# A change to a kernel

A Trainium2 kernel in raw Bass. Each change is traced through the code before it is run; then its result is given, and at the end why.

## The inputs

From the reference program:

~~~python
D_MODEL = 1024
BATCH = 1
SEQ = 256
DEPTH = 1
M_HEADS = 4
M_HEAD_DIM = D_MODEL // (2 * M_HEADS)
M_CHUNK = 64
CONV_W = 4
A_HEADS = 8
A_KV_GROUPS = 2
A_HPG = A_HEADS // A_KV_GROUPS
A_HEAD_DIM = D_MODEL // (2 * A_HEADS)
CMP_BLOCK = 32
CMP_STRIDE = 16
SEL_BLOCK = 64
SEL_TOP_N = 16
WINDOW = 512
Q_BLOCK = 128
FORCED_BONUS = 1e3
NUM_BUCKETS = 32
MAX_DISTANCE = 128
N_EXPERTS = 32
TOP_K = 4
D_EXPERT = D_MODEL
SWIGLU_LIMIT = 7.0
SWIGLU_ALPHA = 1.702
EXPERT_ROWS = 128
EPS = 1e-6
D_MIX = M_HEADS * M_HEAD_DIM + A_HEADS * A_HEAD_DIM
SPLIT_SIZES = (
    M_HEADS * M_HEAD_DIM,
    M_HEADS * M_HEAD_DIM,
    M_HEADS * M_HEAD_DIM,
    M_HEADS * M_HEAD_DIM,
    M_HEADS,
    M_HEADS,
    A_HEADS * A_HEAD_DIM,
    A_KV_GROUPS * A_HEAD_DIM,
    A_KV_GROUPS * A_HEAD_DIM,
    A_KV_GROUPS * A_HEAD_DIM,
    A_KV_GROUPS * A_HEAD_DIM,
    A_KV_GROUPS * A_HEAD_DIM,
    A_KV_GROUPS * A_HEAD_DIM,
    A_HEADS * 3,
)
D_IN = sum(SPLIT_SIZES)
IDX_DIM = 64
def setup_inputs(seed=0):
    out = dict(first_inputs(seed))
    for name, value in second_inputs(seed + 1).items():
        if name != "x":
            out[name + "_2"] = value
    return out
def setup_inputs(seed=0):
    import zlib
    import numpy as np
    out = dict(_drawn_inputs(seed))
    spreads = {}
    factors = {'g_post_ffn': 4.075,
     'pos_cmp_k': 200.0,
     'b_router': 4.311,
     'b_up': 8.0,
     'b_down': 8.0,
     'ada_b_2': 8.0,
     'q_norm_g_2': 8.0,
     'k_norm_g_2': 8.0,
     'idx_k_ln_g_2': 83.279,
     'idx_k_ln_b_2': 200.0,
     'conv_b_2': 8.0,
     'd_skip_2': 5.772,
     'ssm_norm_g_2': 3.676,
     'a_log_2': 29.384}
    for name, (base, spread) in spreads.items():
        noise = np.random.default_rng([zlib.crc32(name.encode()), seed]).standard_normal(out[name].shape)
        drawn = base * np.exp(spread * noise) if base else spread * noise
        out[name] = jnp.asarray(drawn.astype(out[name].dtype))
    for name, factor in factors.items():
        out[name] = (out[name] * factor).astype(out[name].dtype)
    return out
~~~

## The kernel

This version passes the check below. Parts that the changes do not touch are left out, as marked.

~~~python
import itertools
import math
from contextlib import ExitStack, nullcontext
import numpy as np
import concourse.bass as bass
from concourse import mybir
F32 = mybir.dt.float32
F32R = mybir.dt.float32r
BF16 = mybir.dt.bfloat16
I32 = mybir.dt.int32
ALU = mybir.AluOpType
ACT = mybir.ActivationFunctionType
AX = mybir.AxisListType
P = 128
SEQ = 256
TT = SEQ // P
D = 1024
KT = D // P
EPS = 1e-6
# ... lines 20 to 28 left out
QH, KVH, HD = 8, 2, 128
IH, ID = 4, 64
KEEP = min(256, SEQ // 4)
ROT, IROT = HD // 4, ID // 4
THETA = 500000.0
SH, SP, SG, SN = 32, 64, 4, 128
# ... lines 35 to 69 left out
    for at, rot in ((C_FREQ, ROT), (C_FREQ + ROT // 2, IROT)):
# ... lines 71 to 91 left out
    for name, (at, n) in rows.items():
# ... lines 93 to 112 left out
P_Q, P_K, P_V, P_ZA, P_QI, P_KI, P_WI, P_ZS, P_XBC, P_DT, P_G = (
# ... lines 114 to 117 left out
UNITS2 = sum((halves("w_in_2", 0, c) for c in (P_Q, P_Q + 512, P_K)), [])
UNITS2 += [("w_in_2", 0, [(0, P_QI, 256)]), ("w_in_2", 0, [(0, P_QI + 256, 68), (68, P_DT, 32)])]
U_ZA = len(UNITS2)
UNITS2 += halves("w_in_2", 0, P_ZA)
U_XBC = len(UNITS2)
UNITS2 += sum((halves("w_in_2", 0, P_XBC + 512 * n) for n in range(6)), [])
UNITS2 += halves("w_in_2", 0, P_ZA + 512)
U_ZS = len(UNITS2)
UNITS2 += sum((halves("w_in_2", 0, c) for pair in Z_G for c in pair), [])
U_ATT = len(UNITS2)
UNITS2 += halves("w_branch_att_2", 0, 0) + halves("w_branch_att_2", 0, 512)
U_SSM = len(UNITS2)
UNITS2 += [("w_branch_ssm_2", 0, [(0, P * c, P)]) for c in range(KT)]
U_OUT = len(UNITS2)
UNITS2 += halves("w_out_2", 0, 0) + halves("w_out_2", 0, 512)
PLAIN = {0, 1, U_ZA - 1} | set(range(U_XBC, U_ZS - 2)) | {U_ATT, U_ATT + 1}
SPLIT = {u: s for s, u in enumerate(u for u in range(len(UNITS2)) if u not in PLAIN)}
SPLIT_UNIT = list(SPLIT)
RAWS, STAGES = 3, 3
BC = {"q_norm_g_2": (0, HD), "k_norm_g_2": (HD, HD), "idx_k_ln_g_2": (2 * HD, ID), "idx_k_ln_b_2": (2 * HD + ID, ID),
      "dt_bias_2": (2 * HD + 2 * ID, SH), "a_log_2": (2 * HD + 2 * ID + SH, SH), "d_skip_2": (2 * HD + 2 * ID + 2 * SH, SH)}
# ... lines 139 to 146 left out
    def link(self, eng, ins):
        self.n += 1
        ins.then_inc(self.order, 1)
        eng.wait_ge(self.order, self.n)
    def done(self, eng, ins, sem):
        n = self.counts.get(sem.name, 0) + 1
        self.counts[sem.name] = n
        ins.then_inc(sem, 1)
        eng.wait_ge(sem, n)
def two_layers(nc, A, cst_in, c32_in, out):
    with ExitStack() as ctx:
        sems = {}
        def sb(name, shape, dt=F32, at=ctx):
            return at.enter_context(nc.sbuf_tensor(name, shape, dt))
        def sm(name):
            if name not in sems:
                sems[name] = nc.alloc_semaphore(name)
            return sems[name]
# ... lines 165 to 167 left out
        ps = ctx.enter_context(nc.psum_tensor("ps", [P, 8, 512], F32))
# ... lines 169 to 192 left out
        V = Steps(sm("dve_order"))
        S = Steps(sm("act_order"))
# ... lines 195 to 212 left out
        def load_unit(sp, u):
# ... lines 214 to 218 left out
            name, row, parts = UNITS2[u]
            for at, c0, w in parts:
                tall = U_SSM <= u < U_OUT
# ... lines 222 to 226 left out
        def unit_there(eng, u):
            eng.wait_ge(sm(f"u_in{u % RAWS}"), 16 * sum(len(UNITS2[v][2]) for v in range(u % RAWS, u + 1, RAWS)))
        def unit_width(u):
            return sum(w for _, _, w in UNITS2[u][2])
# ... lines 231 to 270 left out
        def norm_squares(act, src, sq, tiles, after=None):
            for i, k in enumerate(tiles):
                if after:
                    act.wait_ge(sm(after[0]), after[1] + i + 1)
                S.done(act, act.activation(sq[:, k, :], src[:, k, :], ACT.Square), sm("sq_ready"))
# ... lines 276 to 280 left out
        def norm_rstd(dve, bank, after):
            dve.wait_ge(*after)
            V.done(dve, dve.tensor_scalar(rstd[:], ps[:, bank, 0:SEQ], 1.0 / D, EPS, ALU.mult, ALU.add), sm("mean_square"))
            dve.wait_ge(sm("rms_ready"), V.counts["mean_square"])
            V.link(dve, dve.reciprocal(rstd[:], rstd[:]))
        def norm_root(act, nth):
            act.wait_ge(sm("mean_square"), nth)
            S.done(act, act.activation(rstd[:], rstd[:], ACT.Sqrt), sm("rms_ready"))
# ... lines 289 to 348 left out
        with nc.Block() as block:
# ... lines 350 to 355 left out
            def _(pool):
# ... lines 357 to 359 left out
                for par in range(2):
                    at = slice(64 * par, 64 * par + 64)
# ... lines 362 to 373 left out
            def _(act):
# ... lines 375 to 407 left out
                def take(i):
                    name, h = HALVES1[i]
                    if h:
                        act.wait_ge(sm("slab_used"), N_OF["in", name] + 1)
                    else:
                        act.wait_ge(sm("in_half"), i // 2 + 1)
                    src = ps[:, i % 2, :]
                    if name in ("v", "tok"):
                        dst, src = (vm[:, h, :], src) if name == "v" else (tokz[:, h, :], src[:, 0:288])
                    else:
                        src = src.rearrange("p (j t) -> p j t", j=2)
                        dst = {"q": zc[:, 2 * h:2 * h + 2, 3:], "k": zc[:, 2 * h:2 * h + 2, 3:], "o": oT[:, 2 * h:2 * h + 2, :],
                               "qa": qaT[:, 2 * h:2 * h + 2, :], "kv": kc4[:, 2 * h:2 * h + 2, :]}[name]
                    S.done(act, act.activation(dst, src, ACT.Sigmoid if name == "o" else ACT.Copy), sm("in_taken"))
# ... lines 422 to 430 left out
                def exps(u):
# ... lines 432 to 434 left out
                    for sl in range(AH):
                        ins = act.activation(L[:, sl, :], L[:, sl, :], ACT.Exp, bias=nmax[:, b, t, sl:sl + 1],
                                             accum_out=esum[:, b, t, sl:sl + 1])
# ... lines 438 to 449 left out
                take(0)
                take(1)
                take(2)
                swap(kvx, 0, "kvx_in")
                table_copy(0)
                take(3)
                swap(ksw, 2, "ksw_in")
                table_copy(1)
                take(4)
                take(5)
# ... lines 460 to 465 left out
                take(6)
# ... lines 467 to 476 left out
                take(7)
# ... lines 478 to 482 left out
                take(8)
                mod_row_copy(act, N_OF["mod", 7], 7, 4, 2)
                take(9)
# ... lines 486 to 492 left out
                take(10)
# ... lines 494 to 496 left out
                take(11)
                turned(3, 0, 2)
                mod_row_copy(act, N_OF["mod", 10], 10, 4, 2)
                take(12)
# ... lines 501 to 505 left out
                take(13)
                turned(4, 2, 4)
            @block.tensor
            def _(pe):
# ... lines 510 to 535 left out
                def scores(u):
                    b, t = UNITS[u]
                    w = (t + 1) * P
                    for hh, par in itertools.product(range(4), range(2)):
                        rows = slice(64 * par, 64 * par + 64)
# ... lines 541 to 601 left out
                for l in range(CMP_BLOCK // 2):
                    for half_of in (slice(0, 64), slice(64, 128)):
# ... lines 604 to 643 left out
                for hh, t, par in itertools.product(range(4), range(TT), range(2)):
                    rows = slice(64 * par, 64 * par + 64)
# ... lines 646 to 691 left out
                for g in range(2):
                    outs = [ps[64 * par:64 * par + 64, 3 + g, :] for par in range(2)]
                    heads = [slice(4 * par + 2 * g, 4 * par + 2 * g + 2) for par in range(2)]
# ... lines 695 to 709 left out
            def _(dve):
                f = gt[:, :, MH:8]
                def logits(u):
# ... lines 713 to 721 left out
                    V.done(dve, dve.tensor_reduce(nmax[:, b, t, :], L[:], AX.X, ALU.max, negate=True), sm("logits_ready"))
# ... lines 723 to 768 left out
                for swapped in range(2):
                    if swapped:
                        dve.wait_ge(sm("kvx_in"), 64)
                    for kind in range(2):
                        for par in range(2):
                            half = slice(64 * par, 64 * par + 64)
# ... lines 775 to 806 left out
                V.link(dve, dve.tensor_reduce(nM[:, 1, :], LM1, AX.X, ALU.max, negate=True))
                V.done(dve, dve.tensor_reduce(nM[:, 0, :], LM0, AX.X, ALU.max, negate=True), sm("running_max"))
# ... lines 809 to 816 left out
                for par in range(2):
                    heads = slice(4 * par, 4 * par + 4)
# ... lines 819 to 825 left out
                V.link(dve, dve.tensor_reduce(nmax[:, 2].rearrange("p t s -> p (t s)"), flat, AX.X, ALU.max))
# ... lines 827 to 830 left out
                for t in range(TT):
                    ok = cst[:, C_VALC + t * NCMP:C_VALC + (t + 1) * NCMP].unsqueeze(1).to_broadcast([P, AH, NCMP])
                    V.link(dve, dve.tensor_tensor(Lc[:, t], Lc[:, t], ok, ALU.mult))
                    V.link(dve, dve.tensor_reduce(esum[:, 2, t, :], Lc[:, t], AX.X, ALU.add))
# ... lines 835 to 845 left out
                for t in (1, 0):
# ... lines 847 to 849 left out
                    V.link(dve, dve.tensor_reduce(den[:, t, :], LM, AX.X, ALU.add))
# ... lines 851 to 899 left out
        with ExitStack() as pe_:
# ... lines 901 to 922 left out
            with nc.Block() as block:
# ... lines 924 to 1028 left out
                def _(act):
                    S.done(act, act.activation(rstd[:, 0:1], cst[:, C_ONES:C_ONES + 1], ACT.Sqrt), sm("root_there"))
                    def take(i):
                        act.wait_ge(sm("slab_used"), N_OF["out", i] + 1)
                        for b in (2 * i, 2 * i + 1):
                            S.done(act, act.activation(two(sq, b), ps[:, b, :], ACT.Square), sm("ysq_ready"))
                        act.wait_ge(sm("gain_ready"), 1)
                        for k in range(4 * i, 4 * i + 4):
                            S.done(act, act.activation(yg[:, k, :], ps[:, k // 2, (k % 2) * SEQ:(k % 2 + 1) * SEQ], ACT.Copy,
                                                       scale=gain[:, k:k + 1]), sm("y_scaled"))
                    take(0)
                    mod_row_copy(act, N_OF["mod", 12], 12, 12, 6)
                    take(1)
# ... lines 1042 to 1044 left out
                    for i in range(KT // 2):
                        act.wait_ge(sm("x1_ready"), i + 1)
                        S.done(act, act.activation(two(sq, i), two(xT, i), ACT.Square), sm("x1sq_ready"))
# ... lines 1048 to 1062 left out
                    for n in range(2 * KT):
                        act.wait_ge(sm("rows_picked"), n + 1)
                        h, k = divmod(n, KT)
                        if n in (9, 15):
                            at = slice(0, 2 * NE if n == 9 else NE)
# ... lines 1068 to 1072 left out
                def _(dve):
# ... lines 1074 to 1083 left out
                    for i in range(KT // 2):
                        pair = slice(2 * i, 2 * i + 2)
# ... lines 1086 to 1116 left out
                    for h in range(2):
                        at = slice(512 * h, 512 * h + 512)
# ... lines 1119 to 1130 left out
                    V.link(dve, dve.tensor_reduce(gsum, rep[:, :, 0:NE], AX.X, ALU.add))
# ... lines 1132 to 1135 left out
                    V.link(dve, dve.tensor_reduce(fl, ps[0:1, 7, 0:NE], AX.X, ALU.max))
# ... lines 1137 to 1147 left out
                    V.link(dve, dve.tensor_reduce(gate4[:].rearrange("p t j -> p (t j)"),
                                                  mine.rearrange("p t j e -> p (t j) e"), AX.X, ALU.add))
# ... lines 1150 to 1172 left out
        with nc.Block() as block:
# ... lines 1174 to 1295 left out
            def _(act):
# ... lines 1297 to 1339 left out
                for t in range(TT):
                    act.wait_ge(s("", "added"), TT * (TOPK - 1) + t + 1)
                    S.done(act, act.activation(sq[:, 4 * t:4 * t + 4, :].rearrange("p k t -> p (k t)"), acc[:, t, :], ACT.Square,
                                               accum_out=ssq[:, t:t + 1]), sm("ssq_ready"))
                act.wait_ge(sm("ssq_mean"), 1)
                S.done(act, act.activation(ssq[:], ssq[:], ACT.Sqrt), sm("ssq_root"))
# ... lines 1346 to 1352 left out
            def _(dve):
# ... lines 1354 to 1415 left out
                V.done(dve, dve.tensor_scalar(ssq[:], ssq[:], 1.0 / D, EPS, ALU.mult, ALU.add), sm("ssq_mean"))
# ... lines 1417 to 1432 left out
        NH = QH + KVH
# ... lines 1434 to 1437 left out
        def make_high(act, u):
            if u not in SPLIT:
                return
            s_ = SPLIT[u]
            unit_there(act, u)
            if s_ >= STAGES:
                act.wait_ge(sm("u_used"), SPLIT_UNIT[s_ - STAGES] + 1)
            act.activation(high[:, s_ % STAGES], raw2[u % RAWS], ACT.Copy).then_inc(sm("u_high"), 1)
        def make_low(dve, u):
            if u not in SPLIT:
                return
            s_ = SPLIT[u]
            dve.wait_ge(sm("u_high"), s_ + 1)
            dve.tensor_tensor(low[:, s_ % STAGES], raw2[u % RAWS], high[:, s_ % STAGES].bitcast(F32), ALU.subtract)\
                .then_inc(sm("u_low"), 1)
# ... lines 1453 to 1485 left out
        bc = sb("bc", [P, 2 * HD + 2 * ID + 3 * SH])
# ... lines 1487 to 1489 left out
        qkv = sb("qkv", [P, TT, (NH + KVH) * HD], at=att2)
# ... lines 1491 to 1496 left out
        if True:
            with nc.Block() as block:
# ... lines 1499 to 1503 left out
                def _(act):
# ... lines 1505 to 1510 left out
                    make_high(act, 2)
# ... lines 1512 to 1514 left out
                    for u in range(3, U_ZA + 2):
                        make_high(act, u)
# ... lines 1517 to 1525 left out
                def _(dve):
                    dve.wait_ge(sm("in_high"), 1)
                    V.done(dve, dve.tensor_tensor(inl[:], hT[:], inh[:].bitcast(F32), ALU.subtract), sm("in_low"))
                    make_low(dve, 2)
# ... lines 1530 to 1542 left out
                    for n in range(4):
                        bank = 2 * n
                        for u in range(2 * n + 3, 2 * n + 5):
                            if u < U_ZA + 2:
                                make_low(dve, u)
                        dve.wait_ge(sm("u_used"), 2 * n + 2)
                        if n < 3:
                            V.done(dve, dve.tensor_copy(qkv[:, :, 512 * n:512 * n + 512], ps[:, bank:bank + 2, :]),
# ... lines 1551 to 1553 left out
        with ExitStack() as pi:
            sq2 = sb("sq2", [P, NH * HD], at=pi)
            ssum = sb("ssum", [P, TT, NH], at=pi)
            rt = sb("rt", [P, 4, NH, ROT // 2], at=pi)
# ... lines 1558 to 1569 left out
            A0 = sq2[:, 0:QH * P].rearrange("p (h t) -> p h t", h=QH)
# ... lines 1571 to 1593 left out
            with nc.Block() as block:
                @block.sync
                def _(sp):
                    for u in range(U_ZA + 4, U_ZS + 2):
# ... lines 1598 to 1611 left out
                def _(act):
# ... lines 1613 to 1619 left out
                    def take(count):
                        for _ in range(count):
                            h = taken[0]
                            if h >= XBC0 and U_ZA + h + 2 in SPLIT:
                                make_high(act, U_ZA + h + 2)
                            if h >= XBC1:
                                silu(h - XBC0 - 2)
                            act.wait_ge(sm("u_used"), U_ZA + h + 1)
                            src = ps[:, h % 2, :].rearrange("p (j t) -> p j t", j=2)
                            if not XBC0 <= h < XBC1:
                                za = h if h < XBC0 else h - (XBC1 - XBC0)
                                S.done(act, act.activation(azT[:, 2 * za:2 * za + 2, :], src, ACT.Silu), sm("half_taken"))
                            else:
                                i = h - XBC0
                                if i == 0:
                                    act.wait_ge(sm("taps_zero"), 1)
                                if i >= 2:
                                    silu(i - 2)
                                for j in range(2):
                                    for tap in range(4):
                                        late = 3 - tap
                                        dst = taps[:, i % 2, tap, j, late:] if late else xbc[:, 2 * i + j, :]
                                        ins = act.activation(dst, src[:, j, 0:SEQ - late], ACT.Copy,
                                                             scale=col("conv_w_2", 24 * tap + 2 * i + j))
                                S.done(act, ins, sm("half_taken"))
                            taken[0] += 1
# ... lines 1646 to 1660 stand in the diff
                    S.done(act, act.activation(kT[:].rearrange("p h t -> p (h t)"), ps[:, 6, :], ACT.Copy), sm("q_ready"))
                    def exps(t):
                        act.wait_ge(sm("b_logits"), t + 1)
                        L = A1 if t else A0
                        for h in range(QH):
                            ins = act.activation(L[:, h, :], L[:, h, :], ACT.Exp, bias=nm2[:, t, h:h + 1],
                                                 accum_out=es2[:, t, h:h + 1])
                        S.done(act, ins, sm("b_exp"))
                    def turned(nth, dst):
                        act.wait_ge(sm("b_p_turned"), nth)
                        S.done(act, act.activation(dst, bank2(6).rearrange("p (h t) -> p h t", h=QH), ACT.Copy),
                               sm("b_pt_ready"))
                    take(4)
                    S.done(act, act.activation(aexp, bcv("a_log_2"), ACT.Exp), sm("a_exp"))
                    act.wait_ge(sm("dt_abs"), 1)
                    S.done(act, act.activation(u_, u_, ACT.Exp), sm("dt_exp"))
# ... lines 1677 to 1683 stand in the diff
                    take(1)
                    turned(3, P1)
                    take(1)
                @block.tensor
                def _(pe):
                    given = [0]
                    def give(count):
                        for _ in range(count):
                            h = given[0]
                            if h >= 2:
                                pe.wait_ge(sm("half_taken"), h - 1)
                            unit_by_columns(pe, U_ZA + h, h % 2, hT, (inh, inl))
                            given[0] += 1
                    def logits(t):
                        w = (t + 1) * P
                        for h in range(IH):
                            half = slice(64 * (h % 2), 64 * (h % 2) + 64)
# ... lines 1701 to 1712 left out
                        for h in range(QH):
                            mm = pe.transpose(ps[:, 6 + h // 4, (h % 4) * P:(h % 4 + 1) * P],
                                              L[:, h, s_ * P:(s_ + 1) * P], idn)
                        mm.then_inc(sm("b_p_turned"), 1)
                    give(2)
                    pe.wait_ge(sm("i_rotated"), TT)
                    for t in range(TT):
                        for j in range(2):
# ... lines 1721 to 1727 stand in the diff
                        for t in range(TT):
                            dst = ps[:, 2 + h // 2, (h % 2) * SEQ + t * P:(h % 2) * SEQ + (t + 1) * P]
                            mm = pe.transpose(dst, qkv[:, t, h * HD:(h + 1) * HD], idn)
                    mm.then_inc(sm("q_turned"), 1)
                    give(1)
                    pe.wait_ge(sm("q_ready"), 1)
                    logits(0)
                    scores(0)
                    give(3)
                    pe.wait_ge(sm("i_scored"), 1)
# ... lines 1738 to 1744 stand in the diff
                    give(2)
                    pe.wait_ge(sm("b_pt_ready"), 1)
                    pe.wait_ge(sm("b_probs"), 2)
                    turn(1, 0)
                    give(1)
                    pe.wait_ge(sm("b_pt_ready"), 2)
                    turn(1, 1)
                    give(1)
                    pe.wait_ge(sm("b_pt_ready"), 3)
                    for h in range(QH):
                        out_h = ps[:, 2 + h // 2, (h % 2) * SEQ:(h % 2 + 1) * SEQ]
                        v0 = (NH + h // (QH // KVH)) * HD
                        pe.matmul(out_h, qkv[:, 0, v0:v0 + HD], P0[:, h, :], start=True, stop=False)
                        mm = pe.matmul(out_h[:, P:SEQ], qkv[:, 1, v0:v0 + HD], P1[:, h, :], start=False, stop=True)
# ... lines 1759 to 1764 stand in the diff
                        V.link(dve, dve.tensor_scalar(mean[:, t:t + 1], mean[:, t:t + 1], 1.0 / ID, None, ALU.mult))
                        V.link(dve, dve.tensor_scalar(ki, ki, mean[:, t:t + 1], None, ALU.subtract))
                        V.link(dve, dve.tensor_tensor(tmp[:, 0:ID], ki, ki, ALU.mult))
# ... lines 1768 to 1773 stand in the diff
                        ki = idt[:, t, 256:320]
                        V.link(dve, dve.tensor_scalar(ki, ki, var[:, t:t + 1], None, ALU.mult))
                        V.link(dve, dve.tensor_tensor(ki, ki, bcv("idx_k_ln_g_2"), ALU.mult))
                        V.link(dve, dve.tensor_tensor(ki, ki, bcv("idx_k_ln_b_2"), ALU.add))
                        x = idt[:, t, 0:320].rearrange("p (h d) -> p h d", h=IH + 1)
                        f0 = ROT // 2
                        V.link(dve, rotate(dve, x, cos[:, t, f0:f0 + IROT // 2], sin[:, t, f0:f0 + IROT // 2],
# ... lines 1781 to 1792 stand in the diff
                        x = qkv[:, t, 0:NH * HD].rearrange("p (h d) -> p h d", h=NH)
                        V.link(dve, dve.tensor_tensor(x, x, ssum[:, t, :].unsqueeze(2).to_broadcast([P, NH, HD]), ALU.mult))
                        V.link(dve, dve.tensor_tensor(x[:, 0:QH], x[:, 0:QH], bcv("q_norm_g_2").unsqueeze(1)
                                                      .to_broadcast([P, QH, HD]), ALU.mult))
                        V.link(dve, dve.tensor_tensor(x[:, QH:], x[:, QH:], bcv("k_norm_g_2").unsqueeze(1)
                                                      .to_broadcast([P, KVH, HD]), ALU.mult))
                        V.done(dve, rotate(dve, x, cos[:, t, 0:ROT // 2], sin[:, t, 0:ROT // 2], ROT // 2, NH),
                               sm("q_rotated"))
# ... lines 1801 to 1803 left out
                    for t in range(TT):
# ... lines 1805 to 1829 left out
                        V.link(dve, dve.scalar_tensor_tensor(L, src, HD ** -0.5, s_.unsqueeze(1).to_broadcast([P, QH, w]),
                                                             ALU.mult, ALU.add))
                        V.done(dve, dve.tensor_reduce(nm2[:, t, :], L, AX.X, ALU.max, negate=True), sm("b_logits"))
# ... lines 1833 to 1853 left out
                    for u in range(U_ZS - 2, U_ZS + 2):
                        make_low(dve, u)
        att2.close()
        GH = SH // SG
        GW = GH * SP
# ... lines 1859 to 1861 left out
        mer = spare.rearrange("p (k t) -> p k t", k=KT)
        with ExitStack() as pj:
            xs = sb("xs", [P, TT, DI], at=pj)
            bt = sb("bt", [P, SG * SN], at=pj)
            xd = sb("xd", [P, GW], at=pj)
            st = sb("st", [P, GW], at=pj)
            cum = sb("cum", [P, TT, SH], at=pj)
            dec = sb("dec", [P, SH], at=pj)
            ecum = sb("ecum", [P, SH], at=pj)
            M = xbc[:, 0:8, :].rearrange("p (u k) t -> p u (k t)", u=2).rearrange("p u (h l) -> p u h l", h=GH)
            L_ = xbc[:, 8:12, :].rearrange("p k t -> p (k t)").rearrange("p (h l) -> p h l", h=GH)
# ... lines 1873 to 1878 stand in the diff
                return bc[:, at:at + w]
            def fill_made(eng, f):
                eng.wait_ge(sm("u_used"), U_ZS + f + 1)
            PAIRS = [(c, g) for g in range(SG) for c in range(TT)]
            TURNS = [(0, 2), (1, 2), (0, 4), (0, 0), (1, 0), (0, 1), (1, 1), (0, 3), (1, 3)]
            TURNED_IN = (0, 6, 7)
            def turned_to(i):
                t, q = TURNS[i]
                return bt[:] if q == 4 else xs[:, t, q * 512:(q + 1) * 512]
            with nc.Block() as block:
                @block.gpsimd
                def _(pool):
                    pool.wait_ge(sm("xs_turned"), 2)
                    for i, (c, g) in enumerate(PAIRS):
                        if i >= 1:
                            pool.wait_ge(sm("seg_summed"), i)
                        gh = slice(g * GH, (g + 1) * GH)
                        pool.tensor_tensor(L_, cst[:, C_LATER:C_LATER + P].unsqueeze(1).to_broadcast([P, GH, P]),
                                           adt[:, c, gh].unsqueeze(2).to_broadcast([P, GH, P]), ALU.mult)\
                            .then_inc(sm("later_ready"), 1)
                @block.sync
                def _(sp):
                    for u in range(U_ZS + 2, U_SSM + 3):
                        load_unit(sp, u)
                @block.scalar
                def _(act):
                    for i in range(9):
                        if i % 3 < 2:
                            act.wait_ge(sm("xs_turned"), i + 1)
                            S.done(act, act.activation(turned_to(i), ps[:, TURNED_IN[i % 3], :], ACT.Copy), sm("xs_ready"))
                    act.wait_ge(sm("dec_in"), 1)
# ... lines 1910 to 1920 stand in the diff
                                if i:
                                    act.wait_ge(sm("zs_used"), i)
                                S.done(act, act.activation(zs[:, :, 256 * (f % 2):256 * (f % 2) + 256],
                                                           src.rearrange("p (t n) -> p t n", t=TT), ACT.Silu), sm("fill_taken"))
                            else:
                                k = 4 * (g % 2) + 2 * (f % 2)
# ... lines 1927 to 1936 stand in the diff
                    for t in range(TT):
                        pe.matmul(ps[:, 1, t * SH:(t + 1) * SH], tri, adt[:, t, :], start=True, stop=True)
                    pe.matmul(ps[:, 1, 2 * SH:3 * SH], cst[:, C_LATER:C_LATER + P], adt[:, 0, :], start=True, stop=True)\
                        .then_inc(sm("cum_summed"), 1)
                    for i, (t, q) in enumerate(TURNS):
                        if i >= 3:
                            if i % 3 < 2:
                                pe.wait_ge(sm("xs_ready"), 2 * (i // 3) + i % 3 - 1)
# ... lines 1945 to 1949 left out
                    def prepare(i):
                        c, g = PAIRS[i]
                        tk = slice(c * P, (c + 1) * P)
# ... lines 1953 to 1962 left out
                    def fill(f):
                        if 2 <= f < 18:
                            pe.wait_ge(sm("fill_taken"), f - 1)
                        elif f >= 18:
                            pe.wait_ge(sm("att_gated"), f - 17)
                        if f < 16 and f % 4 < 2:
                            unit_by_tokens(pe, U_ZS + f, lambda t: ps[:, 4 + f % 2, 256 * t:256 * t + 256])
                        else:
                            unit_by_columns(pe, U_ZS + f, 4 + f % 2, azT if f >= 16 else None, (inh, inl))
# ... lines 1972 to 1977 left out
                    for i, (c, g) in enumerate(PAIRS):
# ... lines 1979 to 1984 left out
                        if i + 1 < len(PAIRS):
# ... lines 1986 to 1994 left out
                        for h in range(GH):
                            mm = pe.matmul(ps[:, 6 + i % 2, h * SP:(h + 1) * SP], M[:, i % 2, h, :],
                                           y[:, c, g * GW + h * SP:g * GW + (h + 1) * SP], start=True, stop=True)
# ... lines 1998 to 2001 left out
                def _(dve):
# ... lines 2003 to 2014 left out
                    for i, (c, g) in enumerate(PAIRS):
                        gw = slice(g * GW, (g + 1) * GW)
                        heads = lambda a: a.rearrange("p (h q) -> p h q", h=GH)
                        gh = slice(g * GH, (g + 1) * GH)
                        V.link(dve, dve.tensor_tensor(heads(y[:, c, gw]), heads(xs[:, c, gw]),
                                                      dts[:, c, gh].unsqueeze(2).to_broadcast([P, GH, SP]), ALU.mult))
                        if c == 0:
                            if g:
                                dve.wait_ge(sm("st_made"), g)
                            V.done(dve, dve.tensor_tensor(heads(xd[:]), heads(y[:, 0, gw]),
# ... lines 2025 to 2034 left out
                        make_low(dve, U_ZS + 2 * i + 2)
# ... lines 2036 to 2043 left out
                        if c == 1:
                            dve.wait_ge(sm("off_made"), g + 1)
                            V.link(dve, dve.tensor_tensor(heads(t5[:]), heads(ps[:, 1, :]),
                                                          ecum[:, gh].unsqueeze(2).to_broadcast([P, GH, SP]), ALU.mult))
                        make_low(dve, U_ZS + 2 * i + 3)
                        dve.wait_ge(sm("y_made"), i + 1)
                        if c == 1:
                            V.link(dve, dve.tensor_tensor(y[:, c, gw], t5[:], ps[:, 6 + i % 2, :], ALU.add))
                        else:
                            V.link(dve, dve.tensor_copy(y[:, c, gw], ps[:, 6 + i % 2, :]))
                        V.link(dve, dve.tensor_tensor(heads(t5[:]), heads(xs[:, c, gw]), bcv("d_skip_2")[:, gh].unsqueeze(2)
                                                      .to_broadcast([P, GH, SP]), ALU.mult))
# ... lines 2056 to 2079 stand in the diff
            otok = xbc[:, 0:8, :].rearrange("p k t -> p (k t)").rearrange("p (t d) -> p t d", t=TT)
            tile2 = lambda a, m: a[:, 2 * m:2 * m + 2, :].rearrange("p k t -> p (k t)")
            SUMS_IN = (6, 7, 4, 5)
            with nc.Block() as block:
                @block.sync
                def _(sp):
                    for u in range(U_SSM + 3, len(UNITS2)):
                        load_unit(sp, u)
                    for h in range(2):
                        for t in range(TT):
                            sp.wait_ge(sm(f"o_ready{t}"), h + 1)
                            at = slice(512 * h, 512 * h + 512)
                            sp.dma_start(out[t * P:(t + 1) * P, at], otok[:, t, at]).then_inc(sm("out_stored"), 16)
                    sp.wait_ge(sm("out_stored"), 16 * 2 * TT)
                @block.tensor
                def _(pe):
                    def turn(batches):
                        for i in batches:
                            if i >= 4:
                                pe.wait_ge(sm("yl_ready"), 2 * (i - 3))
                            for j in range(2):
                                for t in range(TT):
                                    k = 2 * i + j
                                    mm = pe.transpose(ps[:, i % 4, j * SEQ + t * P:j * SEQ + (t + 1) * P],
# ... lines 2104 to 2109 stand in the diff
                    pe.wait_ge(sm("yh_ready"), 16)
                    pe.wait_ge(sm("yl_ready"), 16)
                    for c in range(KT):
                        u = U_SSM + c
                        unit_ready(pe, u)
                        if c >= 4:
                            pe.wait_ge(sm("att_gated"), 4)
                        todo = [(as_tall(a), x, k) for a, x in terms(u, None, (yh, yl)) for k in range(2 * KT)]
                        for i, (a, x, k) in enumerate(todo):
# ... lines 2119 to 2121 left out
                    def out_unit(c, groups):
                        u = U_OUT + c
# ... lines 2124 to 2134 left out
                    for c in range(1, 4):
                        out_unit(c, (range(KT),))
                    for k in range(KT):
                        pe.wait_ge(sm("x3_ready"), k + 1)
                        for t in range(TT):
                            mm = pe.transpose(ps[:, 4 + 2 * t + k // 4, (k % 4) * P:(k % 4 + 1) * P],
                                              xT[:, k, t * P:(t + 1) * P], idn)
                        if k % 4 == 3:
                            mm.then_inc(sm("o_turned"), 1)
# ... lines 2144 to 2149 stand in the diff
                        for j in range(2):
                            kk = 2 * i + j
                            ins = act.activation(yh[:, kk, :], ps[:, i % 4, j * SEQ:(j + 1) * SEQ], ACT.Copy,
                                                 scale=col("ssm_norm_g_2", kk))
                            S.done(act, ins, sm("yh_ready"))
                    for m in range(4):
# ... lines 2156 to 2166 stand in the diff
                        act.wait_ge(sm("o_turned"), h + 1)
                        S.done(act, act.activation(otok[:, 1, 512 * h:512 * h + 512], ps[:, 6 + h, :], ACT.Copy), sm("o_ready1"))
                @block.vector
                def _(dve):
                    def gated(f):
# ... lines 2172 to 2178 stand in the diff
                        dve.wait_ge(sm("yh_ready"), 2 * i + 2)
                        for j in range(2):
                            kk = 2 * i + j
                            V.done(dve, dve.scalar_tensor_tensor(yl[:, kk, :], ps[:, i % 4, j * SEQ:(j + 1) * SEQ],
                                                                 col("ssm_norm_g_2", kk), yh[:, kk, :].bitcast(F32),
                                                                 ALU.mult, ALU.subtract), sm("yl_ready"))
                    make_low(dve, U_SSM + 1)
                    gated(19)
                    for m in range(4):
# ... lines 2188 to 2202 stand in the diff
                        dve.wait_ge(sm("u_used"), U_OUT + 2 * (k // 4) + 2)
                        V.done(dve, dve.scalar_tensor_tensor(xT[:, k, :], ps[:, 2 * (k // 4) + k % 2, (k // 2 % 2) * SEQ:(k // 2 % 2 + 1) * SEQ],
                                                             mod2[:, 16 + k:17 + k], xT[:, k, :], ALU.mult, ALU.add),
                               sm("x3_ready"))
                    for h in range(2):
                        dve.wait_ge(sm("o_turned"), h + 1)
                        V.done(dve, dve.tensor_copy(otok[:, 0, 512 * h:512 * h + 512], ps[:, 4 + h, :]), sm("o_ready0"))
def flat_inputs(inputs, ascontiguous):
    shapes = {
# ... lines 2212 to 2217 left out
        "norm_g_2": (8, P), "w_in_2": (D, -1), "q_norm_g_2": (1, HD), "k_norm_g_2": (1, HD),
# ... lines 2219 to 2239 left out
~~~

## The check

Each version is built for the chip and then run in the instruction-level simulator with its race detector on. The run must end, and the outputs must be finite and agree with the reference within bounds. A version can fail by a data race, a semaphore race, a deadlock, NaN or inf, wrong values, a read of memory that it has not written, or a refusal by the build. The simulator fills memory that was never written with NaN and refuses most reads of bytes that still belong to an earlier tile. The race detector takes semaphore waits and drains, with what follows from them, as order. Queue order serves between TensorE's matmuls and transposes, except in the row-tile case below; on another engine it does not order a compute instruction's write after an earlier compute instruction's read, whatever the distance. It also counts as data races, when nothing orders them, two engines on one PSUM bank and 32-partition quadrant, reads included; two matmuls from different row tiles of one tiling mode into one bank and quadrant; and two Pool instructions in which different Q7 cores both read or both write the same 16 partitions, the cores being counted from each operand's start partition. A wait on an engine's compute instruction covers its earlier compute instructions. Most reads of SBUF or PSUM bytes last written under another tensor's name are refused, padding included.

## Change 1, to the kernel above

~~~diff
--- before.py
+++ after.py
@@ -1646,15 +1646,16 @@
                     act.wait_ge(sm("var_ready"), 1)
                     S.done(act, act.activation(var[:], var[:], ACT.Sqrt), sm("dev_ready"))
                     S.done(act, act.activation(sq2[:], qkv[:, 0, 0:NH * HD], ACT.Square), sm("head_sq"))
-                    take(2)
+                    act.wait_ge(sm("head_sums"), 1)
+                    S.done(act, act.activation(sq2[:], qkv[:, 1, 0:NH * HD], ACT.Square), sm("head_sq"))
+                    take(1)
+                    act.wait_ge(sm("head_sums"), 2)
+                    S.done(act, act.activation(ssum[:], ssum[:], ACT.Sqrt), sm("head_rms"))
+                    take(1)
                     act.wait_ge(sm("i_turned"), 1)
                     S.link(act, act.activation(iqT[:].rearrange("p j t -> p (j t)"), ps[:, 7, :], ACT.Copy))
                     S.done(act, act.activation(ikT[:], ps[:, 6, 0:SEQ], ACT.Copy), sm("i_ready"))
-                    act.wait_ge(sm("head_sums"), 1)
-                    S.done(act, act.activation(sq2[:], qkv[:, 1, 0:NH * HD], ACT.Square), sm("head_sq"))
-                    act.wait_ge(sm("head_sums"), 2)
-                    S.done(act, act.activation(ssum[:], ssum[:], ACT.Sqrt), sm("head_rms"))
-                    take(2)
+                    take(3)
                     act.wait_ge(sm("q_turned"), 1)
                     S.link(act, act.activation(qT[:].rearrange("p h t -> p (h t)"),
                                                ps[:, 2:6, :].rearrange("p b n -> p (b n)"), ACT.Copy))
@@ -1677,7 +1678,7 @@
                     exps(0)
                     take(2)
                     exps(1)
-                    take(2)
+                    take(1)
                     turned(1, P0[:, :, 0:P])
                     take(2)
                     turned(2, P0[:, :, P:SEQ])
@@ -1721,7 +1722,7 @@
                             pe.transpose(ps[:, 7, j * SEQ + t * P:j * SEQ + (t + 1) * P], idt[:, t, j * P:(j + 1) * P], idn)
                         mm = pe.transpose(ps[:, 6, t * P:(t + 1) * P], kd[:, t, :], idn)
                     mm.then_inc(sm("i_turned"), 1)
-                    give(2)
+                    give(3)
                     pe.wait_ge(sm("i_ready"), 1)
                     pe.wait_ge(sm("q_rotated"), TT)
                     for h in range(NH):
@@ -1738,7 +1739,7 @@
                     logits(1)
                     pe.wait_ge(sm("b_logits"), 1)
                     scores(1)
-                    give(4)
+                    give(3)
                     pe.wait_ge(sm("i_scored"), 2)
                     pe.wait_ge(sm("b_probs"), 1)
                     turn(0, 0)
@@ -1759,6 +1760,12 @@
                     mm.then_inc(sm("b_att"), 1)
                 @block.vector
                 def _(dve):
+                    def head_sums(t):
+                        dve.wait_ge(sm("head_sq"), t + 1)
+                        V.link(dve, dve.tensor_reduce(ssum[:, t, :], sq2[:].rearrange("p (h d) -> p h d", h=NH), AX.X,
+                                                      ALU.add))
+                        V.done(dve, dve.tensor_scalar(ssum[:, t, :], ssum[:, t, :], 1.0 / HD, EPS, ALU.mult, ALU.add),
+                               sm("head_sums"))
                     for t in range(TT):
                         ki = idt[:, t, 256:320]
                         V.link(dve, dve.tensor_reduce(mean[:, t:t + 1], ki, AX.X, ALU.add))
@@ -1768,6 +1775,7 @@
                         V.link(dve, dve.tensor_reduce(var[:, t:t + 1], tmp[:, 0:ID], AX.X, ALU.add))
                     V.done(dve, dve.tensor_scalar(var[:], var[:], 1.0 / ID, EPS, ALU.mult, ALU.add), sm("var_ready"))
                     V.link(dve, dve.tensor_scalar(wix[:], idt[:, :, 320:324], IH ** -0.5 * ID ** -0.5, None, ALU.mult))
+                    head_sums(0)
                     dve.wait_ge(sm("dev_ready"), 1)
                     V.link(dve, dve.reciprocal(var[:], var[:]))
                     for t in range(TT):
@@ -1781,12 +1789,7 @@
                                            IROT // 2, IH + 1))
                         V.link(dve, dve.tensor_copy(kd[:, t, 0:ID], ki))
                         V.done(dve, dve.tensor_copy(kd[:, t, ID:], ki), sm("i_rotated"))
-                    for t in range(TT):
-                        dve.wait_ge(sm("head_sq"), t + 1)
-                        V.link(dve, dve.tensor_reduce(ssum[:, t, :], sq2[:].rearrange("p (h d) -> p h d", h=NH), AX.X,
-                                                      ALU.add))
-                        V.done(dve, dve.tensor_scalar(ssum[:, t, :], ssum[:, t, :], 1.0 / HD, EPS, ALU.mult, ALU.add),
-                               sm("head_sums"))
+                    head_sums(1)
                     dve.wait_ge(sm("head_rms"), 1)
                     V.link(dve, dve.reciprocal(ssum[:], ssum[:]))
                     for t in range(TT):
@@ -1873,6 +1876,7 @@
             cb = sb("cb", [P, 2, P], at=pj)
             zs = sb("zs", [P, 2, 512], at=pj)
             t5 = sb("t5", [P, GW], at=pj)
+            squares = sb("squares", [P, GW], at=pj)
             gs = sb("gs", [P, TT, SG], at=pj)
             def bcv(name):
                 at, w = BC[name]
@@ -1910,11 +1914,18 @@
                     S.link(act, act.activation(dec[:], dec[:], ACT.Exp))
                     act.wait_ge(sm("cum_copied"), 1)
                     S.done(act, act.activation(ecum[:], ecum[:], ACT.Exp), sm("dec_ready"))
+                    def square(i):
+                        c, g = PAIRS[i]
+                        act.wait_ge(sm("zs_used"), i + 1)
+                        S.done(act, act.activation(squares[:], y[:, c, g * GW:(g + 1) * GW], ACT.Square,
+                                                   accum_out=gs[:, c, g:g + 1]), sm("squared"))
                     for i, (c, g) in enumerate(PAIRS):
                         act.wait_ge(sm("seg_ready"), i + 1)
                         S.done(act, act.activation(M[:, i % 2], M[:, i % 2], ACT.Exp), sm("seg_exp"))
                         for f in (2 * i, 2 * i + 1):
                             make_high(act, U_ZS + f + 2)
+                            if i and f % 2 == 1:
+                                square(i - 1)
                             fill_made(act, f)
                             src = ps[:, 4 + f % 2, :]
                             if c == 0:
@@ -1927,10 +1938,10 @@
                                 dst = (sgs if g < 2 else mer)[:, k:k + 2, :].rearrange("p k t -> p (k t)")
                                 S.done(act, act.activation(dst, src, ACT.Sigmoid), sm("fill_taken"))
                     S.done(act, act.activation(inh[:], azT[:], ACT.Copy), sm("in_high"))
+                    make_high(act, U_ATT + 2)
+                    square(len(PAIRS) - 1)
                     act.wait_ge(sm("gs_ready"), 1)
                     S.done(act, act.activation(gs[:], gs[:], ACT.Sqrt), sm("gs_rms"))
-                    for u in range(U_ATT + 2, U_SSM):
-                        make_high(act, u)
                 @block.tensor
                 def _(pe):
                     tri = cst[:, C_TRI:C_TRI + P]
@@ -2056,24 +2067,16 @@
                         V.done(dve, dve.tensor_tensor(y[:, c, gw], y[:, c, gw], t5[:], ALU.add), sm("y_out"))
                         dve.wait_ge(sm("fill_taken"), 4 * g + 2)
                         V.done(dve, dve.tensor_tensor(y[:, c, gw], y[:, c, gw], zs[:, c, :], ALU.mult), sm("zs_used"))
-                        V.link(dve, dve.tensor_tensor(t5[:], y[:, c, gw], y[:, c, gw], ALU.mult))
-                        V.link(dve, dve.tensor_reduce(gs[:, c, g:g + 1], t5[:], AX.X, ALU.add))
-                    V.done(dve, dve.tensor_scalar(gs[:], gs[:], 1.0 / GW, EPS, ALU.mult, ALU.add), sm("gs_ready"))
                     dve.wait_ge(sm("in_high"), 2)
                     V.done(dve, dve.tensor_tensor(inl[:], azT[:], inh[:].bitcast(F32), ALU.subtract), sm("in_low"))
+                    dve.wait_ge(sm("squared"), len(PAIRS))
+                    V.done(dve, dve.tensor_scalar(gs[:], gs[:], 1.0 / GW, EPS, ALU.mult, ALU.add), sm("gs_ready"))
                     dve.wait_ge(sm("gs_rms"), 1)
                     V.link(dve, dve.reciprocal(gs[:], gs[:]))
                     for t in range(TT):
                         yv = y[:, t, :].rearrange("p (g q) -> p g q", g=SG)
                         V.link(dve, dve.tensor_tensor(yv, yv, gs[:, t, :].unsqueeze(2).to_broadcast([P, SG, GW]), ALU.mult))
-                    for u in range(U_ATT + 2, U_SSM):
-                        make_low(dve, u)
-                    for f in range(16, 18):
-                        fill_made(dve, f)
-                        dve.wait_ge(sm("fill_taken"), 16)
-                        at = slice(2 * (f - 16), 2 * (f - 16) + 2)
-                        m2 = mer[:, at, :].rearrange("p k t -> p (k t)")
-                        V.done(dve, dve.tensor_tensor(m2, m2, ps[:, 4 + f % 2, :], ALU.mult), sm("att_gated"))
+                    make_low(dve, U_ATT + 2)
         with ExitStack() as pk:
             yh = sb("yh", [P, 2 * KT, SEQ], F32R, at=pk)
             yl = sb("yl", [P, 2 * KT, SEQ], F32R, at=pk)
@@ -2104,6 +2107,7 @@
                                                       y[:, t, k * P:(k + 1) * P], idn)
                             mm.then_inc(sm("y_turned"), 1)
                     turn(range(4))
+                    pe.wait_ge(sm("att_gated"), 2)
                     unit_by_columns(pe, U_ATT + 2, 4, None, (inh, inl))
                     turn(range(4, 8))
                     unit_by_columns(pe, U_ATT + 3, 5, None, (inh, inl))
@@ -2144,6 +2148,8 @@
                 @block.scalar
                 def _(act):
                     for i in range(8):
+                        if i == 2:
+                            make_high(act, U_ATT + 3)
                         if i == 4:
                             make_high(act, U_SSM)
                         act.wait_ge(sm("y_turned"), i + 1)
@@ -2156,11 +2162,12 @@
                         if m == 0:
                             for u in range(U_SSM + 1, U_SSM + 4):
                                 make_high(act, u)
-                        for u in (U_SSM + 2 * m + 4, U_SSM + 2 * m + 5):
-                            if u < U_OUT + 2:
-                                make_high(act, u)
+                        if m < 3:
+                            make_high(act, U_SSM + 2 * m + 4)
                         act.wait_ge(sm("mer_ready"), m + 1)
                         S.done(act, act.activation(tile2(inh, m), tile2(mer, m), ACT.Copy), sm("mh_ready"))
+                        if m < 3:
+                            make_high(act, U_SSM + 2 * m + 5)
                     for u in range(U_OUT + 2, U_OUT + 4):
                         make_high(act, u)
                     for h in range(2):
@@ -2172,7 +2179,11 @@
                         dve.wait_ge(sm("u_used"), U_ZS + f + 1)
                         m2 = tile2(mer, f - 16)
                         V.done(dve, dve.tensor_tensor(m2, m2, ps[:, 4 + f % 2, :], ALU.mult), sm("att_gated"))
+                    gated(16)
+                    gated(17)
                     for i in range(8):
+                        if i == 2:
+                            make_low(dve, U_ATT + 3)
                         if i == 4:
                             make_low(dve, U_SSM)
                             gated(18)
@@ -2188,15 +2199,16 @@
                         if m == 0:
                             make_low(dve, U_SSM + 2)
                             make_low(dve, U_SSM + 3)
-                        for u in (U_SSM + 2 * m + 4, U_SSM + 2 * m + 5):
-                            if u < U_OUT + 2 and m < 3:
-                                make_low(dve, u)
+                        if m < 3:
+                            make_low(dve, U_SSM + 2 * m + 4)
                         dve.wait_ge(sm("u_used"), U_SSM + 2 * m + 2)
                         V.link(dve, dve.tensor_tensor(tile2(sgs, m), tile2(sgs, m), ps[:, SUMS_IN[m], :], ALU.mult))
                         V.done(dve, dve.tensor_tensor(tile2(mer, m), tile2(mer, m), tile2(sgs, m), ALU.add), sm("mer_ready"))
                         dve.wait_ge(sm("mh_ready"), m + 1)
                         V.done(dve, dve.tensor_tensor(tile2(inl, m), tile2(mer, m), tile2(inh, m).bitcast(F32), ALU.subtract),
                                sm("ml_ready"))
+                        if m < 3:
+                            make_low(dve, U_SSM + 2 * m + 5)
                     for u in range(U_OUT + 2, U_OUT + 4):
                         make_low(dve, u)
                     for k in range(KT):
~~~

### Trace

1. Hunks in order.
- ACT, attention block: second head Square and the `ssum` root move ahead of `i_turned`; takes regrouped 1, 1, 3, and a later `take(2)` becomes 1.
- PE: `give(2)` to 3, `give(4)` to 3.
- DVE: `head_sums(t)` helper; t=0 before `dev_ready`, t=1 after the rotations.
- `squares` [P, 512] F32 added under `pj`.
- ACT: `square(i)` writes `squares` and `gs`, increments `squared`; only `make_high(U_ATT + 2)` stays in this block.
- DVE: t5 square and reduce removed; `gs` scaling waits `squared` 8; only `make_low(U_ATT + 2)` stays; products for f=16, 17 removed.
- Next block: PE waits `att_gated` 2; ACT and DVE split `U_ATT + 3` at i == 2; DVE runs `gated(16)`, `gated(17)`; half of the SSM splits move behind the mer steps.

2. Do takes and gives still balance? Takes were 2+2+4+2+2+2+1+1 = 16. They are now 1+1+3+4+2+1+2+1+1 = 16. Gives: 2+3+1+3+3+2+1+1 = 16. First trips: PE gives h=0, 1, increments `i_turned`, then gives h=2, 3, 4. h=4 waits `half_taken` 3, which is ACT's first trip of `take(3)`. ACT reaches it after `i_turned`, already issued. Middle: h=9..11 are given before `turn(0, 0)`; ACT takes 9, 10, runs `exps(1)`, takes 11, then waits `b_p_turned` 1. h=11 waits `half_taken` 10, met by the take of h=9. Last: h=14 and 15 fall between turns as before. No cycle in the printed lines.

3. `head_sums(0)` waits `head_sq` 1. ACT issues that Square after `dev_ready`, for which it needs only `var_ready` 1, and DVE has issued that. ACT then overwrites `sq2` after `head_sums` 1, and that completion covers the earlier tensor_reduce. The root waits `head_sums` 2; DVE gets there through `dev_ready`, already given. DVE's reciprocal still waits `head_rms` 1. Ordered.

4. `square(i - 1)` at f = 2i+1 waits `zs_used` i. Can ACT block DVE's iteration i-1? For i=1, DVE iteration 0 needs highs of U_ZS+2 and U_ZS+3, made by ACT at f=0 and 1, and `fill_taken` 2. ACT had both before f=3. For i=7, DVE iteration 6 needs U_ZS+14 and +15, made at f=12 and 13. The new wait sits behind those. PE's needs in iteration i-1 are partly left out; fill 2i+1 waits `fill_taken` 2i, and ACT has 2i+1 by then.

5. Data of `square`: y is written by DVE and covered by `zs_used` i+1; `squares` is written by ACT alone, each Square closed by its own `S.done`. `gs[:, c, g:g+1]` is written as accumulator output for all eight pairs, and DVE scales it after `squared` 8. Operands are SBUF fp32 and an accumulator output is legal for ScalarE. DVE multiplies y by `gs` only after `gs_rms`, thus after all squares. The eight slots cover [2, 4], so no NaN is left.

6. Which raw slots does the split move touch? `RAWS` is 3 and readers use `raw2[u % RAWS]`. Each att `halves` call supplies two units: U_ATT..U_ATT+3, consistent with the removed loop `range(U_ATT + 2, U_SSM)` and with PE's `U_ATT + 3`. Hence U_SSM = U_ATT+4. SP's unchanged line in the scan block is `for u in range(U_ZS + 2, U_SSM + 3): load_unit(sp, u)`. Its last trip loads U_SSM+2 = U_ATT+6, whose slot is that of U_ATT+3.

7. U_ATT+3 is not in `PLAIN`, so ACT and DVE both read its raw slot in `make_high` and `make_low`. Before the change both ran in this block. Now they run at i == 2 of the next block's loops. `load_unit`'s waits (lines 214 to 218) are left out. The passing code must order the refill after those two reads. It cannot do so through `u_used` of U_ATT+3, if blocks are separated, since PE consumes that unit only in the next block, both before and after. That leaves the split's own progress, `u_high`/`u_low`, as the natural guard.

8. Are the blocks separated? In the final block, PE's first work is `turn(range(4))`, which transposes `y` for i < 4 with no wait at all. The last writes to `y` are DVE's `V.link` multiplies by `gs` at the end of the preceding block, which increment only `dve_order`; no PE wait on it stands there. Different engines are unsynchronized, and the passing version satisfies the race detector. So the block's end must carry an ordering of engines. With it, no engine begins the final block until SP has finished the scan block.

9. Run the end by hand. DVE ends with `make_low(U_ATT + 2)`, so `u_low` counts up to SPLIT[U_ATT+2]+1. SP loads U_SSM+1 = U_ATT+5 into U_ATT+2's slot: allowed. SP then needs U_ATT+3 lowered, count SPLIT[U_ATT+3]+1, one more than anything issued in this block. ACT, DVE and PE finish and stand at the block's end; SP never gets there. `make_low(dve, U_ATT + 3)` lies beyond it. Cycle: SP on DVE's split, DVE on the block's end, that end on SP. The old range ended exactly at the last unit whose slot the block itself freed.

10. Could the refill lack such a wait? Then U_SSM+2 would overwrite U_ATT+3's raw data before it is split, giving wrong weights. That is less likely, as the passing code needed a guard against the same overwrite while the splits sat late in the block.

11. Remaining places. PE waits `att_gated` 2 before reusing bank 4 with U_ATT+2; `gated(16)` and `gated(17)` precede everything on DVE and need `u_used` from the scan block. Bank 5 is covered too. `att_gated` still totals 4. For m = 0..2 the SSM splits cover U_SSM+4..+9, the last two being U_OUT and U_OUT+1, so no unit is lost. ACT's make_high(U_SSM+5) comes after `mer_ready` 1, which needs `u_used` U_SSM+2, independent of that unit.

12. Weighing: the regrouped attention and the Squares close. The one certain fault is SP's load of U_SSM+2 in a block that no longer splits U_ATT+3. Forecast: the kernel hangs at the end of the scan block. The residual doubt is the unseen wait inside `load_unit`.

Verdict before the run: it deadlocks (chance of passing: 8 in 100).

### Result

The version deadlocked.

~~~text
DeadlockException: Deadlock detected!
simulate(): machine quiescent with 5 timeline(s) still parked — deadlock:
  Core 0: PL waits for ACT, ACT waits for PL.
  The program has branches, so an instruction said to be still to come may never run.
  Core 0: PL is stuck at I-7731 (EventSemaphore, just after kernel.py:1900): barrier_Pool_Activation_PE_DVE_SP_gather (Sem96) is 3 and must be >= 4. ACT I-8782 (Drain, just after kernel.py:2175) would add 1, but comes 57 instructions after I-7723, where ACT is stuck; 4 more instructions would add to it.
  Core 0: ACT is stuck at I-7723 (EventSemaphore, just before kernel.py:2158): barrier_Pool_Activation_PE_DVE_SP_release (Sem97) is 0 and must be >= 1. PL I-7732 (EventSemaphore) would add 4, but comes 1 instruction after I-7731, where PL is stuck; 1 more instruction would add to it.
  Core 0: SP is stuck at I-6183 (DMACopy, kernel.py:224): u_low (Sem176) is 26 and must be >= 27. DVE I-8655 (TensorTensor, kernel.py:1451) would add 1, but comes 12 instructions after I-7727, where DVE is stuck; 12 more instructions would add to it.
  Core 0: PE is stuck at I-7725 (EventSemaphore, just before kernel.py:2106): barrier_Pool_Activation_PE_DVE_SP_release (Sem97) is 0 and must be >= 1. PL I-7732 (EventSemaphore) would add 4, but comes 1 instruction after I-7731, where PL is stuck; 1 more instruction would add to it.
  ... the rest is left out
~~~

## Trying a fix

Step 9 found this: SP's DMACopy at line 224 has `u_low` 26 and needs 27, the count that `make_low(dve, U_ATT + 3)` adds beyond the block barrier. The repair must move only the load of `U_SSM + 2` behind that barrier, keeping the moved split.

~~~diff
--- before.py
+++ after.py
@@ -1903,5 +1903,5 @@
                 @block.sync
                 def _(sp):
-                    for u in range(U_ZS + 2, U_SSM + 3):
+                    for u in range(U_ZS + 2, U_SSM + 2):
                         load_unit(sp, u)
                 @block.scalar
@@ -2087,5 +2087,5 @@
                 @block.sync
                 def _(sp):
-                    for u in range(U_SSM + 3, len(UNITS2)):
+                    for u in range(U_SSM + 2, len(UNITS2)):
                         load_unit(sp, u)
                     for h in range(2):
~~~

SP now ends the scan block with `U_SSM + 1`, whose slot `make_low(dve, U_ATT + 2)` frees there. The next block starts with `U_SSM + 2`, freed at i == 2; every unit is still loaded once and in order. The later splits close: each waits for an earlier SSM unit whose low half DVE has already made. A race behind the scan block's barrier, hidden by the hang, is a remaining risk and looks small. Chance of passing: 88 in 100.

The patched version passed the check.

The run confirms the moved load, and with it the regrouped takes and the later splits; it was not made on a chip. The patch cures the fault and keeps the whole change. It gives up one overlap: `U_SSM + 2` is no longer requested in the scan block. The forecast has each later split wait for "an earlier SSM unit". That holds for the splits of U_SSM+4 to U_SSM+9, but not for all the later ones: `SPLIT_UNIT[s_ - STAGES]` gives U_ATT+2 for U_SSM+1 and U_OUT for U_OUT+3.

## Why change 1 failed

A wait before a block's barrier cannot be met by an instruction behind it. The rule comes from the code and the message. Before the change, the loop over `range(U_ATT + 2, U_SSM)` lowered U_ATT+3 inside the scan block, so the same load line was safe there. These are real semaphore waits in the program, so a chip would hang too (not run).

The trace in hindsight. The forecast of the hang was right, by the true cause. Steps 6 to 9 decided it: slot sharing, the block barrier, and a count one short. Step 2 is false in "h=14 and 15 fall between turns": h=14 does, but h=15 is given after `turn(1, 1)`, the last; the balance of 16 stands. Steps 7 and 9 inferred the guard inside `load_unit` from left-out lines, and step 8 inferred the barrier; the message confirms both. It also settles step 10's doubt, since the refill does wait. The patched version's pass bears out step 12's reading that the regrouped attention and the Squares close.

To carry over. When a split or other release of a ring slot moves into a later block, check the loads still issued in the earlier block: none of them may wait for a release that now lies behind the block's barrier.
